# A change to a kernel

A Trainium2 kernel in Tile for eight cores. Each change is traced through the code before it is run; then its result is given, and at the end why.

## The inputs

From the reference program:

~~~python
D_MODEL = 1024
BATCH = 1
SEQ = 512
DEPTH = 1
PLE_DIM = 256
SB_HEADS = 8
SB_HEAD_DIM = 64
SB_BLOCK = 128
RET_HEADS = 8
RET_QK_DIM = 64
RET_V_DIM = 128
RET_CHUNK = 128
ROPE_BASE = 10000.0
D_FF = 2816
CONV_WIDTH = 3
EPS = 1e-6
SB_W = SB_HEADS * SB_HEAD_DIM
RET_QK_W = RET_HEADS * RET_QK_DIM
RET_V_W = RET_HEADS * RET_V_DIM
IN_SPLITS = (SB_W, SB_W, SB_W, RET_QK_W, RET_QK_W, RET_V_W, RET_V_W, D_MODEL, D_MODEL)
D_IN = SB_W * 3 + RET_QK_W * 2 + RET_V_W * 2 + D_MODEL * 2
kernel_name = "hybrid_stickbreak_retention_convglu_ple"
_drawn_inputs = setup_float32
def setup_float32(seed: int = 0) -> dict:
    key = jax.random.key(0)
    ks = jax.random.split(key, 20)
    def nrm(k, shape, fan_in):
        return jax.random.normal(k, shape, jnp.float32) * (fan_in ** -0.5)
    def gain(k, shape):
        return 1.0 + 0.1 * jax.random.normal(k, shape, jnp.float32)
    L = DEPTH
    return {
        "x": jax.random.normal(ks[0], (BATCH, SEQ, D_MODEL), jnp.float32),
        "p": jax.random.normal(ks[1], (DEPTH, BATCH, SEQ, PLE_DIM), jnp.float32),
        "g_mix": gain(ks[2], (L, D_MODEL)),
        "w_in": nrm(ks[3], (L, D_MODEL, D_IN), D_MODEL),
        "sb_q_gain": gain(ks[4], (L, SB_HEADS, SB_HEAD_DIM)),
        "sb_k_gain": gain(ks[5], (L, SB_HEADS, SB_HEAD_DIM)),
        "ret_norm_gain": gain(ks[6], (L, RET_HEADS, RET_V_DIM)),
        "w_branch_sb": nrm(ks[7], (L, SB_W, D_MODEL), SB_W),
        "w_branch_ret": nrm(ks[8], (L, RET_V_W, D_MODEL), RET_V_W),
        "w_out": nrm(ks[9], (L, D_MODEL, D_MODEL), D_MODEL),
        "g_ffn": gain(ks[10], (L, D_MODEL)),
        "w_up": nrm(ks[11], (L, D_MODEL, 2 * D_FF), D_MODEL),
        "conv_w": nrm(ks[12], (L, CONV_WIDTH, D_FF), CONV_WIDTH),
        "conv_b": 0.02 * jax.random.normal(ks[13], (L, D_FF), jnp.float32),
        "w_down": nrm(ks[14], (L, D_FF, D_MODEL), D_FF),
        "g_ple": gain(ks[15], (L, D_MODEL)),
        "w_ple_gate": nrm(ks[16], (L, D_MODEL, D_MODEL), D_MODEL),
        "w_ple_proj": nrm(ks[17], (L, PLE_DIM, D_MODEL), PLE_DIM),
    }
def setup_float32(seed=0):
    import zlib
    import numpy as np
    out = dict(_drawn_inputs(seed))
    spreads = {}
    factors = {'sb_q_gain': 3.773, 'sb_k_gain': 3.613, 'conv_b': 6.035, 'g_ple': 3.797}
    for name, (base, spread) in spreads.items():
        noise = np.random.default_rng([zlib.crc32(name.encode()), seed]).standard_normal(out[name].shape)
        drawn = base * np.exp(spread * noise) if base else spread * noise
        out[name] = __import__('jax').numpy.asarray(drawn.astype(out[name].dtype))
    for name, factor in factors.items():
        out[name] = (out[name] * factor).astype(out[name].dtype)
    return out
def setup_inputs():
    return {k: jnp.asarray(v).astype(jnp.bfloat16) for k, v in setup_float32(0).items()}
~~~

## The kernel

This version passes the check below. Parts that the changes do not touch are left out, as marked.

~~~python
import contextlib
import numpy as np
import ml_dtypes
from concourse import mybir
import concourse.bass as bass
from concourse.libnrt import PhysicalAddress, get_dma_mask_from_physical, logical_to_physical_core_id
G = [list(range(8))]
AF = mybir.ActivationFunctionType
OP = mybir.AluOpType
BF = mybir.dt.bfloat16
F32 = mybir.dt.float32
I32 = mybir.dt.int32
EPS = 1e-6
def input_shard_spec():
    return {}
def _rot():
    half = 32
    inv = 10000.0 ** (-np.arange(half) * 2.0 / 64)
    t = np.arange(512)
    ang = (t[None, :].astype(np.float32) * inv[:, None].astype(np.float32)).astype(np.float64)
    cos, sin = np.cos(ang), np.sin(ang)
    tab = np.zeros((8, 128, 2, 512))
# ... lines 23 to 32 left out
def kernel(tc, ins, outs):
# ... lines 34 to 40 left out
    ENG = mybir.EngineType
    with tc.sbuf_pool(name="sb", bufs=1) as P, tc.sbuf_pool(name="wk", bufs=1) as W, tc.psum_pool(
        name="ps", bufs=1
    ) as PS, tc.manual_schedule(engines={ENG.PE, ENG.Activation, ENG.DVE, ENG.Pool, ENG.SP}):
        def psum(n, bank, shape=(128, 512), dt=F32):
            return PS.tile(list(shape), dt, name=n, tag=f"bank{bank}")
        def after(dma, inst):
            tc.add_manual_dep(
                dma.ins, inst.ins.name,
                mybir.DependencyInfo(mybir.DependencyClass.Sync, mybir.DependencyReason.DATA),
                reason="load order",
            )
        r_gt = P.tile([128, 8, 2, 64], BF, name="r_gt")
        r_yr = P.tile([128, 8, 64], BF, name="r_yr")
        r_ys = P.tile([128, 9, 64], BF, name="r_ys")
        NP = 4
        r_h = [P.tile([128, 8, 2, 64], BF, name=f"r_h{a}") for a in range(NP)]
        r_rs = P.tile([128, 8, 64], F32, name="r_rs")
        r_d = [P.tile([128, 8, n_, 32], BF, name=f"r_d{i}") for i, n_ in enumerate((8, 4, 4))]
        r_o = P.tile([128, 2, 8, 256], BF, name="r_o")
        shared = [r_gt, r_yr, r_ys, *r_h, r_rs, *r_d, r_o]
        with contextlib.ExitStack() as stack:
            nsem = [0]
            def send(o, s, wait=None, **kw):
                i = nsem[0]
                cc = ccs[0]
                inc = cc.remote_dma_broadcast_einops(o, s, remote_sem=cc.sems[i], **kw)
                if wait is not None:
                    cc.wait_inc(cc.sems[i], inc, acquire=[wait])
                    nsem[0] += 1
                return inc
            gmr = P.tile([8, 128], BF, name="gmr")
            vec = P.tile([18, 128], BF, name="vec")
            cvb = P.tile([4, 352], BF, name="cvb")
            nc.scalar.preload_act_table_set("natural_log_exp_and_others")
            nc.scalar.dma_start(out=gmr[:], in_=ins["g_mix"][0].rearrange("(a b) -> a b", b=128))
            xt = P.tile([128, 4, 1024], BF, name="xt", tag="xt")
            for i in range(4):
                nc.sync.dma_start(out=xt[:, i, :], in_=x[i * 128:(i + 1) * 128, :])
            wqk = P.tile([128, 8, 128], BF, name="wqk")
            nc.sync.dma_start(out=wqk[:, :, 0:64], in_=wi[:, :, ds(pid * 64, 64)])
            nc.sync.dma_start(out=wqk[:, :, 64:128], in_=wi[:, :, ds(pid * 64 + 512, 64)])
            wqr = P.tile([128, 8, 128], BF, name="wqr")
            nc.sync.dma_start(out=wqr[:, :, 0:64], in_=wi[:, :, ds(pid * 64 + 1536, 64)])
            nc.sync.dma_start(out=wqr[:, :, 64:128], in_=wi[:, :, ds(pid * 64 + 2048, 64)])
            wv = P.tile([128, 8, 192], BF, name="wv")
            nc.sync.dma_start(out=wv[:, :, 64:192], in_=wi[:, :, ds(pid * 128 + 2560, 128)])
            nc.sync.dma_start(out=wv[:, :, 0:64], in_=wi[:, :, ds(pid * 64 + 1024, 64)])
            rot = P.tile([128, 2, 512], BF, name="rot")
            nc.sync.dma_start(out=rot[:].rearrange("p a b -> p (a b)"), in_=r_dram[ds(pid * 128, 128), :])
            wg = P.tile([128, 8, 128], BF, name="wg")
            nc.sync.dma_start(out=wg[:], in_=wi[:, :, ds(pid * 128 + 3584, 128)])
            xm = P.tile([64, 1024], BF, name="xm")
            nc.sync.dma_start(out=xm[:], in_=x[ds(pid * 64, 64), :])
            pm = P.tile([64, 256], BF, name="pm")
            nc.sync.dma_start(out=pm[:], in_=ins["p"][0, 0][ds(pid * 64, 64), :])
            wgt = P.tile([128, 8, 256], BF, name="wgt")
            nc.sync.dma_start(out=wgt[:], in_=wi[:, :, ds(pid * 256 + 4608, 256)])
            wbr = P.tile([128, 8, 1024], BF, name="wbr", tag="wbr")
# ... lines 100 to 102 left out
            wbs = P.tile([128, 4, 1024], BF, name="wbs", tag="wbs")
# ... lines 104 to 106 left out
            wo = P.tile([128, 8, 1024], BF, name="wo")
            wo_d = ins["w_out"][0].rearrange("(k p) c -> p k c", p=128)
            def oload(i):
                return nc.sync.dma_start(out=wo[:, :, i * 256:i * 256 + 256], in_=wo_d[:, :, i * 256:i * 256 + 256])
            for i in range(3):
                oload(i)
            zt = P.tile([128, 512], BF, name="zt")
            nc.vector.memset(zt[:], 0.0)
            eps = P.tile([128, 1], F32, name="eps")
            nc.vector.memset(eps[:], EPS)
            half = P.tile([128, 1], F32, name="half")
            nc.vector.memset(half[:], -0.5)
            ident = P.tile([128, 128], BF, name="ident")
            def select(t, val, op, fill, sg=1):
                nc.gpsimd.memset(t[:], val)
                nc.gpsimd.affine_select(
                    out=t[:], in_=t[:], compare_op=op, fill=fill, base=0, pattern=[[-sg, 128]], channel_multiplier=sg,
                )
            def const(n):
                return P.tile([128, 128], BF, name=n)
            select(ident, 1.0, OP.is_equal, 0.0)
            nc.gpsimd.dma_start(out=vec[16:17, 0:64], in_=ins["sb_q_gain"][0][ds(pid, 1), :])
            nc.gpsimd.dma_start(out=vec[16:17, 64:128], in_=ins["sb_k_gain"][0][ds(pid, 1), :])
            nc.gpsimd.dma_start(out=vec[17:18, :], in_=ins["ret_norm_gain"][0][ds(pid, 1), :])
            nc.gpsimd.dma_start(out=vec[0:8, :], in_=ins["g_ffn"][0].rearrange("(a b) -> a b", b=128))
            nc.gpsimd.dma_start(out=vec[8:16, :], in_=ins["g_ple"][0].rearrange("(a b) -> a b", b=128))
            c_blk, c_mneg, c_tri, c_nid, c_cm, c_perm = [const("c" + n) for n in ("blk", "mneg", "tri", "nid", "cm", "perm")]
            c_none, c_o128, c_o1024 = [const("c" + n) for n in ("none", "o128", "o1024")]
# ... lines 135 to 145 left out
            for r_, c_ in ((32, 0), (0, 32), (96, 64), (64, 96)):
                nc.gpsimd.tensor_copy(c_perm[r_:r_ + 32, c_:c_ + 32], ident[r_:r_ + 32, r_:r_ + 32])
            nc.gpsimd.dma_start(out=cvb[0:3, :], in_=ins["conv_w"][0][:, ds(pid * 352, 352)])
            nc.gpsimd.dma_start(out=cvb[3:4, :], in_=ins["conv_b"][:, ds(pid * 352, 352)])
            abt = []
            for b in range(3):
                ab = W.tile([128, 514], BF, name="ab", bufs=3)
                nc.gpsimd.memset(ab[:, 0:2], 0.0)
                abt.append(ab)
            nc.gpsimd.memset(r_o[:], 0.0)
            cc = stack.enter_context(
                tc.collective(replica_groups=G, shared_outs=[t[:] for t in shared], sems=15)
# ... lines 158 to 160 left out
            for _ in range(5):
                nc.tensor.matmul(wm[:], lhsT=zt[:, 0:128], rhs=zt[:], start=True, stop=True)
            hT = P.tile([128, 8, 512], BF, name="hT", tag="hT")
            vp = psum("vp", 1, (128, 64), BF)
            nc.tensor.transpose(vp[:, 0:8], gmr[:], ident[0:8, 0:8])
            gm = P.tile([128, 8], F32, name="gm")
            nc.vector.tensor_copy(gm[:], vp[:, 0:8])
            ss4 = P.tile([128, 4], F32, name="ss4")
            def sumsq(i):
                junk = W.tile([128, 1024], BF, name="junk", bufs=2)
                nc.scalar.activation(junk[:], xt[:, i, :], AF.Square, accum_out=ss4[:, i:i + 1])
            def tr(i, hf):
                tp = psum("tp", (2 + i * 2 + hf) % 8, (128, 512), BF)
                for k in range(4):
                    kk = hf * 4 + k
                    nc.tensor.transpose(tp[:, k * 128:k * 128 + 128], xt[:, i, kk * 128:kk * 128 + 128], ident[:])
                if i >= 2 and hf == 1:
                    for k in range(4):
                        nc.scalar.mul(hT[:, 4 + k, i * 128:i * 128 + 128], tp[:, k * 128:k * 128 + 128], gm[:, 4 + k:5 + k])
                else:
                    nc.vector.tensor_tensor(
                        out=hT[:, hf * 4:hf * 4 + 4, i * 128:i * 128 + 128],
# ... lines 183 to 194 left out
            junk = W.tile([128, 1024], BF, name="junk", bufs=2)
            nc.vector.tensor_tensor_reduce(
                out=junk[:], in0=xt[:, 3, :], in1=xt[:, 3, :], scale=1.0, scalar=0.0,
                op0=OP.mult, op1=OP.add, accum_out=ss4[:, 3:4],
            )
            def projk(t, w, lo, hi, ks):
                for k in ks:
                    nc.tensor.matmul(t[0:hi - lo, :], lhsT=w[:, k, lo:hi], rhs=hT[:, k, :], start=(k == 0), stop=(k == 7))
            def projh(t, w, hf):
                for k in range(8):
                    nc.tensor.matmul(t[:, hf * 256:hf * 256 + 256], lhsT=w[:, k, :], rhs=hT[:, k, hf * 256:hf * 256 + 256], start=(k == 0), stop=(k == 7))
# ... lines 206 to 208 left out
            ln4 = P.tile([128, 4], F32, name="ln4")
            r4 = P.tile([128, 4], F32, name="r4")
            nc.scalar.activation(ln4[:], ss4[:], AF.Ln, bias=eps[:], scale=1.0 / 1024)
            nc.scalar.activation(r4[:], ln4[:], AF.Exp, scale=-0.5)
            e4 = P.tile([128, 4], BF, name="e4")
            nc.vector.tensor_scalar(out=e4[:], in0=ss4[:], scalar1=EPS / 1024, scalar2=EPS * EPS, op0=OP.mult, op1=OP.add)
            rhi = P.tile([128, 4], BF, name="rhi")
            nc.vector.tensor_copy(rhi[:], r4[:])
            sq = W.tile([128, 512], BF, name="sq")
# ... lines 218 to 223 left out
            rb = P.tile([128, 512], F32, name="rb")
# ... lines 225 to 229 left out
            lnq = W.tile([128, 512], F32, name="lnq", tag="ln")
            nc.scalar.activation(lnq[:], msq[:], AF.Ln)
            rsq = W.tile([128, 512], F32, name="rsq", tag="rs")
            nc.scalar.activation(rsq[:], lnq[:], AF.Exp, scale=-0.5)
            projh(p_qr, wqr, 1)
            pq = W.tile([128, 512], BF, name="pq")
            t1 = W.tile([128, 512], BF, name="t1")
            t2 = W.tile([128, 512], BF, name="t2")
# ... lines 238 to 240 left out
            vv = P.tile([128, 4, 192], BF, name="vv")
            pvs = [psum("pv", 7), None]
            def vproj(t):
                for k in range(8):
                    nc.tensor.matmul(
                        pvs[t // 2][:, (t % 2) * 192:(t % 2) * 192 + 192], lhsT=hT[:, k, t * 128:t * 128 + 128], rhs=wv[:, k, :],
                        start=(k == 0), stop=(k == 7),
                    )
            def vevac(i2):
                nc.vector.tensor_tensor(
                    out=vv[:, i2 * 2:i2 * 2 + 2, :], in0=pvs[i2][:, 0:384].rearrange("p (a b) -> p a b", a=2),
                    in1=r4[:, i2 * 2:i2 * 2 + 2].unsqueeze(2).to_broadcast([128, 2, 192]), op=OP.mult,
                )
# ... lines 254 to 257 left out
            vt = P.tile([128, 18], F32, name="vt")
            nc.vector.tensor_copy(vt[:], vp2[:, 0:18])
            g_ffn, g_ple = vt[:, 0:8], vt[:, 8:16]
            qkg = P.tile([128, 2], F32, name="qkg")
# ... lines 262 to 269 left out
            rq = P.tile([64, 512], BF, name="rq")
            rk = P.tile([64, 512], BF, name="rk")
# ... lines 272 to 274 left out
            qn = P.tile([64, 512], BF, name="qn")
            kn = P.tile([64, 512], BF, name="kn")
# ... lines 277 to 279 left out
            S = P.tile([128, 4, 512], BF, name="S")
# ... lines 281 to 294 left out
            def zmm(j):
                _, a, b = segs[j]
                nc.tensor.matmul(zb[j][:, a:b], lhsT=kn[:, j * 128:j * 128 + 128], rhs=qn[:, 128 * j:], start=True, stop=False)
                nc.tensor.matmul(zb[j][:, a:a + 128], lhsT=ident[:], rhs=c_mneg[:], start=False, stop=True)
# ... lines 299 to 303 left out
            sqr = W.tile([128, 512], BF, name="sqr", tag="sq")
# ... lines 305 to 310 left out
            lnr = W.tile([128, 512], F32, name="lnr", tag="ln")
            nc.scalar.activation(lnr[:], msr[:], AF.Ln, bias=eps[:])
            rsr = W.tile([128, 512], F32, name="rsr", tag="rs")
            nc.scalar.activation(rsr[:], lnr[:], AF.Exp, scale=-0.5)
            nc.scalar.preload_act_table_set("softplus")
            yn = W.tile([128, 512], BF, name="yn", tag="t2")
            rg5 = P.tile([128, 1], F32, name="rg5")
            nc.vector.tensor_scalar(out=rg5[:], in0=vt[:, 17:18], scalar1=0.5, scalar2=None, op0=OP.mult)
            g05 = P.tile([128, 8], F32, name="g05")
            nc.vector.tensor_scalar(out=g05[:], in0=g_ffn, scalar1=0.5, scalar2=None, op0=OP.mult)
            nc.vector.scalar_tensor_tensor(out=yn[:], in0=yr[:], scalar=rg5[:], in1=rsr[:], op0=OP.mult, op1=OP.mult)
            gr = W.tile([128, 512], BF, name="gr")
            nc.vector.tensor_tensor(out=gr[:], in0=p_g[:], in1=rb[:], op=OP.mult)
            spt = [P.tile([128, 512], BF, name="sp0"), P.tile([128, 384], BF, name="sp1"), P.tile([128, 384], BF, name="sp2")]
            snt = [P.tile([128, 512], BF, name="sn0"), P.tile([128, 384], BF, name="sn1"), P.tile([128, 384], BF, name="sn2")]
# ... lines 326 to 333 left out
            gts = [W.tile([128, 512], BF, name="gts", bufs=2) for _ in range(2)]
# ... lines 335 to 338 left out
            A = P.tile([128, 4, 512], BF, name="A")
            wps = {}
            def wmm(j):
                n = 512 - 128 * j
                w_ = wps[j] = psum("w", (0, 4, 6, 5)[j])
                nc.tensor.matmul(w_[:, 0:n], lhsT=c_nid[:], rhs=sof(snt, j, 0, n), start=True, stop=False)
                nc.tensor.matmul(w_[:, 0:n], lhsT=c_tri[:], rhs=sof(spt, j, 0, n), start=False, stop=(j == 3))
                for j2 in range(j + 1, 4):
                    o = 128 * (j2 - j)
                    nc.tensor.matmul(w_[:, o:n], lhsT=c_none[:], rhs=sof(spt, j2, 0, n - o), start=False, stop=(j2 == 3))
            for j in (3, 2, 1, 0):
                wmm(j)
            thg = W.tile([128, 512], BF, name="thg", tag="pq")
            nc.scalar.activation(thg[:], gr[:], AF.Tanh, scale=0.5)
            gsl = W.tile([128, 512], BF, name="gsl", tag="t1")
            nc.vector.scalar_tensor_tensor(out=gsl[:], in0=thg[:], scalar=1.0, in1=gr[:], op0=OP.add, op1=OP.mult)
            s_yr = P.tile([128, 8, 64], BF, name="s_yr")
# ... lines 356 to 359 left out
            s_gt = P.tile([128, 2, 8, 64], BF, name="s_gt")
# ... lines 361 to 364 left out
            for k in range(8):
                nc.tensor.transpose(pxm[:, k, :], xm[:, k * 128:k * 128 + 128], ident[0:64, 0:64])
            pcv = psum("pcv", 3, (128, 12), BF)
            for i, (lo, hi) in enumerate(((0, 128), (128, 256), (256, 352))):
                nc.tensor.transpose(pcv[0:hi - lo, i * 4:i * 4 + 4], cvb[:, lo:hi], ident[0:4, 0:4])
            ppt = psum("ppt", 2, (128, 2, 64), BF)
            for k in range(2):
                nc.tensor.transpose(ppt[:, k, :], pm[:, k * 128:k * 128 + 128], ident[0:64, 0:64])
            cvt = P.tile([128, 12], F32, name="cvt")
            nc.vector.tensor_copy(cvt[:, 0:8], pcv[:, 0:8])
            nc.vector.tensor_copy(cvt[0:96, 8:12], pcv[0:96, 8:12])
            pT = P.tile([128, 2, 64], BF, name="pT")
            nc.vector.tensor_copy(pT[:], ppt[:])
            ysb = psum("ysb", 1)
            for j in range(4):
                nc.tensor.matmul(ysb[0:64, 128 * j:], lhsT=vv[:, j, 0:64], rhs=A[:, j, 128 * j:], start=(j == 0), stop=(j == 3))
            s_ys = P.tile([64, 8, 64], BF, name="s_ys")
# ... lines 382 to 387 left out
            xTm = P.tile([128, 8, 64], F32, name="xTm")
            xTg = P.tile([128, 8, 64], F32, name="xTg")
            nc.vector.tensor_copy(xTm[:], pxm[:])
            nc.gpsimd.tensor_tensor(out=xTg[:], in0=xTm[:], in1=g_ffn.unsqueeze(2).to_broadcast([128, 8, 64]), op=OP.mult)
            wup_d = ins["w_up"][0].rearrange("(k p) c -> p k c", p=128)
            wa = P.tile([128, 8, 352], BF, name="wa")
            wu = P.tile([128, 8, 352], BF, name="wu")
            def wload(w_, off, i):
                return nc.sync.dma_start(out=w_[:, i * 4:i * 4 + 4, :], in_=wup_d[:, i * 4:i * 4 + 4, ds(pid * 352 + off, 352)])
            wload(wa, 0, 0)
            wload(wa, 0, 1)
            gtv = r_gt[:].rearrange("p r b f -> p (r b) f")
            mr = W.tile([128, 8, 64], BF, name="mr", tag="ln")
            msb = W.tile([128, 8, 64], BF, name="msb", tag="rs")
            mg = W.tile([128, 8, 64], BF, name="mg")
            def branch(t, w_, src, n_k, c0, gw):
                for c in range(gw):
                    cc_ = c0 + c
                    for k in range(n_k):
                        nc.tensor.matmul(t[:, c, :], lhsT=w_[:, k, cc_ * 128:cc_ * 128 + 128], rhs=src(k), start=(k == 0), stop=(k == n_k - 1))
            for g_ in range(2):
                pb = psum("pbr", (2, 3)[g_], (128, 4, 64))
                branch(pb, wbr, lambda k: r_yr[:, k, :], 8, g_ * 4, 4)
                h = slice(g_ * 4, g_ * 4 + 4)
                nc.vector.scalar_tensor_tensor(out=mr[:, h], in0=gtv[:, 8 + g_ * 4:12 + g_ * 4, :], scalar=1.0, in1=pb[:], op0=OP.add, op1=OP.mult)
            pbs = []
            for i in range(4):
                pbs.append(psum("pbs", (7, 5, 6, 3)[i], (128, 2, 64)))
                branch(pbs[i], wbs, lambda k: r_ys[:, 2 * k + 1, :], 4, i * 2, 2)
            def m1(i):
                h = slice(i * 2, i * 2 + 2)
                nc.vector.scalar_tensor_tensor(out=msb[:, h], in0=gtv[:, h], scalar=1.0, in1=pbs[i][:], op0=OP.add, op1=OP.mult)
            def m2(a, b):
                h = slice(a * 2, b * 2)
                nc.vector.tensor_tensor(out=mg[:, h], in0=msb[:, h], in1=mr[:, h], op=OP.add)
            m1(0)
            m1(1)
# ... lines 425 to 428 left out
            s_h = P.tile([128, 8, 64], BF, name="s_h")
            x2T = P.tile([128, 8, 64], F32, name="x2T")
            sq2 = W.tile([128, 8, 64], BF, name="sq2")
            nc.scalar.preload_act_table_set("natural_log_exp_and_others")
            for q in range(4):
# ... lines 434 to 439 left out
                for c in range(2):
                    cc_ = q * 2 + c
                    nc.vector.scalar_tensor_tensor(out=s_h[:, cc_, :], in0=po[:, c, :], scalar=g05[:, cc_:cc_ + 1], in1=xTg[:, cc_, :], op0=OP.mult, op1=OP.add)
                send(r_h[q][:], s_h[:, h, :], r_h[q][:], repeat="R p c f -> S p R c f")
                l_x2 = nc.vector.scalar_tensor_tensor(out=x2T[:, h], in0=po[:], scalar=0.5, in1=xTm[:, h], op0=OP.mult, op1=OP.add)
                nc.scalar.activation(sq2[:, h], x2T[:, h], AF.Square)
            after(wload(wu, 2816, 0), l_x2)
            blks = [(0, 128), (128, 256), (256, 352)]
            pu = {}
            def up(nm, b, ps_):
                if (nm, b) not in pu:
                    pu[nm, b] = psum(f"up_{nm}{b}", {"a0": 3, "a1": 7, "a2": 5, "u0": 4, "u1": 0, "u2": 1}[f"{nm}{b}"], (128, 8, 64))
                w = wa if nm == "a" else wu
                lo, hi = blks[b]
                for q in ps_:
                    for k in (2 * q, 2 * q + 1):
                        nc.tensor.matmul(pu[nm, b][0:hi - lo], lhsT=w[:, k, lo:hi], rhs=r_h[q][:, :, k % 2, :], start=(k == 0), stop=(k == 7))
            for b in range(3):
                up("a", b, [0])
            pm2 = psum("pm2", 6)
            for k in range(8):
                nc.tensor.matmul(pm2[:, 0:64], lhsT=c_o1024[:], rhs=sq2[:, k, :], start=(k == 0), stop=(k == 7))
            ln2 = W.tile([128, 64], F32, name="ln2")
            nc.scalar.activation(ln2[:], pm2[:, 0:64], AF.Ln, bias=eps[:])
            s_rs = P.tile([128, 64], F32, name="s_rs")
            l_rs = nc.scalar.activation(s_rs[:], ln2[:], AF.Exp, scale=-0.5)
            send(r_rs[:], s_rs[:], r_rs[:], repeat="R p f -> S p R f")
            after(wload(wu, 2816, 1), l_rs)
            nc.scalar.preload_act_table_set("gelu_apprx_tanh_and_others")
            for b in range(3):
                up("a", b, [1])
            rsv = r_rs[:].rearrange("p a b -> p (a b)")
            ges = []
            wd = P.tile([128, 3, 1024], BF, name="wd")
            wpp = P.tile([128, 2, 1024], BF, name="wpp", tag="xt")
            wpg = P.tile([128, 8, 1024], BF, name="wpg", tag="wbr")
            act = []
            def conv(b):
                n = blks[b][1] - blks[b][0]
                ab, c0 = abt[b], W.tile([128, 512], F32, name="c0", bufs=3)
                wcol = lambda j: cvt[0:n, b * 4 + j:b * 4 + j + 1]
                first = nc.vector.tensor_tensor(out=ab[0:n, 2:], in0=pu["a", b][0:n].rearrange("p a b -> p (a b)"), in1=rsv[0:n], op=OP.mult)
                nc.scalar.mul(c0[0:n], ab[0:n, 2:514], wcol(2))
                return first, c0, wcol, n
            def conv2(b, c0, wcol, n):
                ab = abt[b]
                nc.vector.scalar_tensor_tensor(out=c0[0:n], in0=ab[0:n, 1:513], scalar=wcol(1), in1=c0[0:n], op0=OP.mult, op1=OP.add)
                nc.vector.scalar_tensor_tensor(out=c0[0:n], in0=ab[0:n, 0:512], scalar=wcol(0), in1=c0[0:n], op0=OP.mult, op1=OP.add)
                ge = c0
                nc.scalar.activation(ge[0:n], c0[0:n], AF.Gelu_apprx_tanh, bias=wcol(3))
                nc.gpsimd.tensor_tensor(out=ge[0:n], in0=ge[0:n], in1=rsv[0:n], op=OP.mult)
                ges.append(ge)
            def gate_u(b):
                n = blks[b][1] - blks[b][0]
                at = P.tile([128, 512], BF, name=f"act{b}")
                nc.vector.tensor_tensor(out=at[0:n], in0=ges[b][0:n], in1=pu["u", b][0:n].rearrange("p a b -> p (a b)"), op=OP.mult)
                act.append(at)
            cs = {}
            for b in range(3):
                up("a", b, [2, 3])
            cs[0] = conv(0)
            after(nc.sync.dma_start(
                out=wd[:, 0:2, :],
                in_=ins["w_down"][0][ds(pid * 352, 256), :].rearrange("(k p) c -> p k c", p=128),
            ), cs[0][0])
            nc.sync.dma_start(out=wd[0:96, 2, :], in_=ins["w_down"][0][ds(pid * 352 + 256, 96), :])
            nc.sync.dma_start(out=wpp[:], in_=ins["w_ple_proj"][0].rearrange("(k p) c -> p k c", p=128))
            wpg_d = ins["w_ple_gate"][0].rearrange("(k p) c -> p k c", p=128)
            for i in range(4):
                nc.sync.dma_start(out=wpg[:, i * 2:i * 2 + 2, :], in_=wpg_d[:, i * 2:i * 2 + 2, :])
            up("u", 0, range(4))
            cs[1] = conv(1)
            conv2(0, *cs[0][1:])
            cs[2] = conv(2)
            conv2(1, *cs[1][1:])
            up("u", 1, range(4))
            conv2(2, *cs[2][1:])
            gate_u(0)
            up("u", 2, range(4))
            gate_u(1)
            gate_u(2)
            pps = P.tile([128, 2, 256], BF, name="pps")
            gp32 = P.tile([128, 8], F32, name="gp32")
            nc.vector.tensor_scalar(out=gp32[:], in0=g_ple, scalar1=1.0 / 32, scalar2=None, op0=OP.mult)
            x3T = P.tile([128, 2, 8, 32], F32, name="x3T")
            x3g = P.tile([128, 2, 8, 32], BF, name="x3g")
            x3h = P.tile([128, 2, 8, 32], BF, name="x3h")
            x3l = P.tile([128, 2, 8, 32], BF, name="x3l")
            sq3 = P.tile([128, 2, 8, 32], BF, name="sq3")
            sda = P.tile([128, 2, 8, 8, 32], BF, name="sda", tag="hT")
            th = P.tile([128, 2, 256], BF, name="th")
            xp = P.tile([128, 2, 256], F32, name="xp")
            qd = P.tile([128, 2, 256], BF, name="qd")
            s_o = P.tile([128, 2, 256], BF, name="s_o")
            pds = {}
            def down(hf, c, ks):
                if (hf, c) not in pds:
                    pds[hf, c] = psum("pd", (3, 7, 5, 6, 4, 0, 1, 2)[c], (128, 256))
                for b in ks:
                    n = blks[b][1] - blks[b][0]
                    nc.tensor.matmul(
                        pds[hf, c][:], lhsT=wd[0:n, b, c * 128:c * 128 + 128],
                        rhs=act[b][0:n].rearrange("p (s f) -> p s f", s=8)[:, :, hf * 32:hf * 32 + 32],
                        start=(b == 0), stop=(b == 2),
                    )
            def evac(hf, c):
                src = pds[hf, c][:].rearrange("p (s f) -> p s f", s=8)
                if c % 2 == 0:
                    nc.scalar.copy(sda[:, hf, :, c, :], src)
                else:
                    nc.vector.tensor_copy(sda[:, hf, :, c, :], src)
            def exchange(i, hf, c0, c1):
                send(r_d[i][:], sda[:, hf, :, c0:c1, :], r_d[i][:], rearrange="R p S c f -> S p R c f")
            def qt(t, cq):
                return t[cq * 32:cq * 32 + 32]
            def gather(i, hf, c0, c1, bank):
                ps_ = psum("psum_q", bank)
                n = (c1 - c0) * 32
                for r in range(8):
                    nc.tensor.matmul(ps_[:, 0:n], lhsT=ident[:], rhs=r_d[i][:, r, :, :].rearrange("p c f -> p (c f)"), start=(r == 0), stop=(r == 7))
                s = (slice(None), hf, slice(c0, c1))
                nc.vector.tensor_tensor(out=x3T[s], in0=ps_[:, 0:n].rearrange("p (c f) -> p c f", f=32), in1=x2T[:, c0:c1, hf * 32:hf * 32 + 32], op=OP.add)
                nc.vector.tensor_tensor(out=x3g[s], in0=x3T[s], in1=gp32[:, c0:c1].unsqueeze(2).to_broadcast([128, c1 - c0, 32]), op=OP.mult)
                nc.scalar.activation(sq3[s], x3T[s], AF.Square)
            def hilo(hf, c0, c1):
                s = (slice(None), hf, slice(c0, c1))
                nc.scalar.copy(x3h[s], x3T[s])
                nc.gpsimd.tensor_tensor(out=x3l[s], in0=x3T[s], in1=x3h[s], op=OP.subtract)
            pg = [None, None]
            pms, pt = [None, None], [None, None]
            def msum(hf):
                pms[hf] = psum("pms", (2, 3)[hf], (128, 1))
                for cq in range(4):
                    for k in range(8):
                        nc.tensor.matmul(qt(pms[hf], cq), lhsT=sq3[:, hf, k, :], rhs=c_o1024[:, 0:1], start=(k == 0), stop=(k == 7))
            def ple(hf, ks):
                if pg[hf] is None:
                    pg[hf] = psum("pg", (6, 4)[hf], (128, 256))
                for k in ks:
                    for cq in range(4):
                        nc.tensor.matmul(qt(pg[hf], cq), lhsT=x3g[:, hf, k, :], rhs=wpg[:, k, cq * 256:cq * 256 + 256], start=(k == 0), stop=(k == 7))
            def tok(hf):
                pt[hf] = psum("pt", (0, 1)[hf], (128, 256))
                for o in range(2):
                    for cq in range(4):
                        oo = qt(pt[hf], cq)[:, o * 128:o * 128 + 128]
                        nc.tensor.matmul(oo, lhsT=x3h[:, hf, cq * 2 + o, :], rhs=ident[:], start=True, stop=False)
                        nc.tensor.matmul(oo, lhsT=x3l[:, hf, cq * 2 + o, :], rhs=ident[:], start=False, stop=True)
            def newton(hf):
                y0 = W.tile([128, 1], F32, name="y0", bufs=2)
                nc.vector.tensor_scalar(out=y0[:], in0=pms[hf][:], scalar1=EPS, scalar2=None, op0=OP.add)
                nc.gpsimd.tensor_tensor(out=y0[:], in0=y0[:], in1=half[:], op=OP.pow)
                nc.gpsimd.tensor_scalar(out=y0[:], in0=y0[:], scalar1=16.0, scalar2=None, op0=OP.mult)
                nc.scalar.activation(th[:, hf], pg[hf][:], AF.Tanh, scale=y0[:, 0:1])
                yield
                yield
                yield
            def xpart(hf):
                nc.vector.tensor_tensor(out=xp[:, hf], in0=pps[:, hf], in1=pt[hf][:], op=OP.add)
            def gated(hf):
                nc.vector.tensor_tensor(out=qd[:, hf], in0=th[:, hf], in1=pps[:, hf], op=OP.mult)
            def final(hf):
                nc.vector.tensor_tensor(out=s_o[:, hf], in0=qd[:, hf], in1=xp[:, hf], op=OP.add)
            for c in range(4):
                down(0, c, [0, 1])
            ppp = psum("ppp", 2)
            for hf in range(2):
                for k in range(2):
                    for cq in range(4):
                        nc.tensor.matmul(
                            qt(ppp, cq)[:, hf * 256:hf * 256 + 256], lhsT=pT[:, k, hf * 32:hf * 32 + 32],
                            rhs=wpp[:, k, cq * 256:cq * 256 + 256], start=(k == 0), stop=(k == 1),
                        )
            nc.scalar.mul(pps[:].rearrange("p a b -> p (a b)"), ppp[:], 0.5)
            for c in range(8):
                down(0, c, [2] if c < 4 else [0, 1, 2])
                evac(0, c)
            exchange(0, 0, 0, 8)
            for c in range(8):
                down(1, c, [0, 1, 2])
                evac(1, c)
                if c == 3:
                    exchange(1, 1, 0, 4)
            exchange(2, 1, 4, 8)
            gather(0, 0, 0, 8, 3)
            hilo(0, 0, 8)
            gather(1, 1, 0, 4, 7)
            hilo(1, 0, 4)
            ple(0, range(4))
            msum(0)
            na, nb = newton(0), newton(1)
            ple(0, range(4, 8))
            for _ in range(3):
                next(na)
            gather(2, 1, 4, 8, 5)
            hilo(1, 4, 8)
            tok(0)
            xpart(0)
            msum(1)
            ple(1, range(8))
            tok(1)
            next(nb)
            gated(0)
            next(nb)
            final(0)
            next(nb)
            xpart(1)
            gated(1)
            final(1)
            pieces = [(0, 0, 128), (1, 0, 64), (1, 64, 128)]
            so_sem = [cc.sems[nsem[0] + i] for i in range(3)]
# ... lines 651 to 664 left out
            for hf in range(2):
                for cq in range(4):
                    (nc.sync, nc.scalar)[cq % 2].dma_start(out=ov[hf, cq], in_=r_o[cq * 32:cq * 32 + 32, hf])
~~~

## The check

Each version is built for the chip and then run in the instruction-level simulator with its race detector on. The run must end, and the outputs must be finite and agree with the reference within bounds. A version can fail by a data race, a semaphore race, a deadlock, NaN or inf, wrong values, a read of memory that it has not written, or a refusal by the build. The simulator fills memory that was never written with NaN and refuses most reads of bytes that still belong to an earlier tile. Tile gives a tile its slot at its first write; tiles of one tag take their slots in the order in which the code first writes them, while other ready work may be reordered; a deadlock over slots is found when the kernel is built.

## Change 1, to the kernel above

~~~diff
--- before.py
+++ after.py
@@ -114,8 +114,8 @@
             nc.vector.memset(zt[:], 0.0)
             eps = P.tile([128, 1], F32, name="eps")
             nc.vector.memset(eps[:], EPS)
-            half = P.tile([128, 1], F32, name="half")
-            nc.vector.memset(half[:], -0.5)
+            mhalf = P.tile([128, 1], F32, name="mhalf")
+            nc.vector.memset(mhalf[:], -0.5)
             ident = P.tile([128, 128], BF, name="ident")
             def select(t, val, op, fill, sg=1):
                 nc.gpsimd.memset(t[:], val)
@@ -446,16 +446,30 @@
             after(wload(wu, 2816, 0), l_x2)
             blks = [(0, 128), (128, 256), (256, 352)]
             pu = {}
-            def up(nm, b, ps_):
-                if (nm, b) not in pu:
-                    pu[nm, b] = psum(f"up_{nm}{b}", {"a0": 3, "a1": 7, "a2": 5, "u0": 4, "u1": 0, "u2": 1}[f"{nm}{b}"], (128, 8, 64))
-                w = wa if nm == "a" else wu
-                lo, hi = blks[b]
-                for q in ps_:
-                    for k in (2 * q, 2 * q + 1):
-                        nc.tensor.matmul(pu[nm, b][0:hi - lo], lhsT=w[:, k, lo:hi], rhs=r_h[q][:, :, k % 2, :], start=(k == 0), stop=(k == 7))
-            for b in range(3):
-                up("a", b, [0])
+            def bank(nm):
+                if nm not in pu:
+                    n = 256 if nm == "y" else 512
+                    pu[nm] = psum(f"up_{nm}", {"a0": 3, "a1": 7, "x": 5, "u0": 4, "u1": 0, "y": 1}[nm], (128, n // 64, 64))
+                return pu[nm]
+            def up(nm, ps_):
+                t, w, (lo, hi) = bank(nm), wa if nm[0] == "a" else wu, blks[int(nm[1])]
+                for k in ks_of(ps_):
+                    nc.tensor.matmul(t[:], lhsT=w[:, k, lo:hi], rhs=r_h[k // 2][:, :, k % 2, :], start=(k == 0), stop=(k == 7))
+            def ks_of(ps_):
+                return [2 * q + i for q in ps_ for i in range(2)]
+            def up_x(ps_):
+                t = bank("x")
+                for k in ks_of(ps_):
+                    for i in range(4):
+                        w = wa[:, k, 256 + i * 32:288 + i * 32] if i < 3 else wu[:, k, 320:352]
+                        nc.tensor.matmul(t[i * 32:i * 32 + 32], lhsT=w, rhs=r_h[k // 2][:, :, k % 2, :], start=(k == 0), stop=(k == 7))
+            def up_y():
+                t = bank("y")
+                for k in range(8):
+                    for i in range(2):
+                        nc.tensor.matmul(t[i * 64:i * 64 + 64], lhsT=wu[:, k, 256:320], rhs=r_h[k // 2][:, i * 4:i * 4 + 4, k % 2, :], start=(k == 0), stop=(k == 7))
+            up("a0", [0])
+            up("a1", [0])
             pm2 = psum("pm2", 6)
             for k in range(8):
                 nc.tensor.matmul(pm2[:, 0:64], lhsT=c_o1024[:], rhs=sq2[:, k, :], start=(k == 0), stop=(k == 7))
@@ -466,65 +480,69 @@
             send(r_rs[:], s_rs[:], r_rs[:], repeat="R p f -> S p R f")
             after(wload(wu, 2816, 1), l_rs)
             nc.scalar.preload_act_table_set("gelu_apprx_tanh_and_others")
-            for b in range(3):
-                up("a", b, [1])
+            up("a0", [1, 2, 3])
+            up("a1", [1, 2, 3])
             rsv = r_rs[:].rearrange("p a b -> p (a b)")
-            ges = []
             wd = P.tile([128, 3, 1024], BF, name="wd")
             wpp = P.tile([128, 2, 1024], BF, name="wpp", tag="xt")
             wpg = P.tile([128, 8, 1024], BF, name="wpg", tag="wbr")
-            act = []
+            act = [P.tile([128, 512], BF, name=f"act{b}") for b in range(3)]
+            c0s = [W.tile([128, 512], F32, name="c0", bufs=3) for _ in range(3)]
+            def rows(b):
+                return blks[b][1] - blks[b][0]
+            def wcol(b, j):
+                return cvt[0:rows(b), b * 4 + j:b * 4 + j + 1]
+            def flat(t):
+                return t.rearrange("p a b -> p (a b)")
             def conv(b):
-                n = blks[b][1] - blks[b][0]
-                ab, c0 = abt[b], W.tile([128, 512], F32, name="c0", bufs=3)
-                wcol = lambda j: cvt[0:n, b * 4 + j:b * 4 + j + 1]
-                first = nc.vector.tensor_tensor(out=ab[0:n, 2:], in0=pu["a", b][0:n].rearrange("p a b -> p (a b)"), in1=rsv[0:n], op=OP.mult)
-                nc.scalar.mul(c0[0:n], ab[0:n, 2:514], wcol(2))
-                return first, c0, wcol, n
-            def conv2(b, c0, wcol, n):
-                ab = abt[b]
-                nc.vector.scalar_tensor_tensor(out=c0[0:n], in0=ab[0:n, 1:513], scalar=wcol(1), in1=c0[0:n], op0=OP.mult, op1=OP.add)
-                nc.vector.scalar_tensor_tensor(out=c0[0:n], in0=ab[0:n, 0:512], scalar=wcol(0), in1=c0[0:n], op0=OP.mult, op1=OP.add)
-                ge = c0
-                nc.scalar.activation(ge[0:n], c0[0:n], AF.Gelu_apprx_tanh, bias=wcol(3))
-                nc.gpsimd.tensor_tensor(out=ge[0:n], in0=ge[0:n], in1=rsv[0:n], op=OP.mult)
-                ges.append(ge)
-            def gate_u(b):
-                n = blks[b][1] - blks[b][0]
-                at = P.tile([128, 512], BF, name=f"act{b}")
-                nc.vector.tensor_tensor(out=at[0:n], in0=ges[b][0:n], in1=pu["u", b][0:n].rearrange("p a b -> p (a b)"), op=OP.mult)
-                act.append(at)
-            cs = {}
-            for b in range(3):
-                up("a", b, [2, 3])
-            cs[0] = conv(0)
+                n, src = rows(b), pu[("a0", "a1", "x")[b]]
+                first = nc.vector.tensor_tensor(out=abt[b][0:n, 2:], in0=flat(src[0:n]), in1=rsv[0:n], op=OP.mult)
+                nc.scalar.mul(c0s[b][0:n], abt[b][0:n, 2:514], wcol(b, 2))
+                return first
+            def tap(eng, b, j):
+                n = rows(b)
+                eng.scalar_tensor_tensor(out=c0s[b][0:n], in0=abt[b][0:n, j:j + 512], scalar=wcol(b, j), in1=c0s[b][0:n], op0=OP.mult, op1=OP.add)
+            def gelu(b):
+                n = rows(b)
+                nc.scalar.activation(c0s[b][0:n], c0s[b][0:n], AF.Gelu_apprx_tanh, bias=wcol(b, 3))
+            def gate(out_, ge, u):
+                nc.vector.tensor_tensor(out=out_, in0=ge, in1=flat(u), op=OP.mult)
+            l_ab = conv(0)
             after(nc.sync.dma_start(
                 out=wd[:, 0:2, :],
                 in_=ins["w_down"][0][ds(pid * 352, 256), :].rearrange("(k p) c -> p k c", p=128),
-            ), cs[0][0])
+            ), l_ab)
             nc.sync.dma_start(out=wd[0:96, 2, :], in_=ins["w_down"][0][ds(pid * 352 + 256, 96), :])
             nc.sync.dma_start(out=wpp[:], in_=ins["w_ple_proj"][0].rearrange("(k p) c -> p k c", p=128))
             wpg_d = ins["w_ple_gate"][0].rearrange("(k p) c -> p k c", p=128)
             for i in range(4):
                 nc.sync.dma_start(out=wpg[:, i * 2:i * 2 + 2, :], in_=wpg_d[:, i * 2:i * 2 + 2, :])
-            up("u", 0, range(4))
-            cs[1] = conv(1)
-            conv2(0, *cs[0][1:])
-            cs[2] = conv(2)
-            conv2(1, *cs[1][1:])
-            up("u", 1, range(4))
-            conv2(2, *cs[2][1:])
-            gate_u(0)
-            up("u", 2, range(4))
-            gate_u(1)
-            gate_u(2)
+            up_x(range(4))
+            conv(1)
+            tap(nc.vector, 0, 1)
+            tap(nc.gpsimd, 1, 1)
+            tap(nc.vector, 0, 0)
+            gelu(0)
+            up("u0", range(4))
+            conv(2)
+            tap(nc.gpsimd, 2, 1)
+            tap(nc.vector, 1, 0)
+            gelu(1)
+            up("u1", range(4))
+            gate(act[0][:], c0s[0][:], pu["u0"][:])
+            tap(nc.vector, 2, 0)
+            gelu(2)
+            up_y()
+            gate(act[1][:], c0s[1][:], pu["u1"][:])
+            gate(act[2][64:96], c0s[2][64:96], pu["x"][96:128])
+            for i in range(2):
+                gate(act[2][0:64, i * 256:i * 256 + 256], c0s[2][0:64, i * 256:i * 256 + 256], pu["y"][i * 64:i * 64 + 64])
             pps = P.tile([128, 2, 256], BF, name="pps")
             gp32 = P.tile([128, 8], F32, name="gp32")
             nc.vector.tensor_scalar(out=gp32[:], in0=g_ple, scalar1=1.0 / 32, scalar2=None, op0=OP.mult)
             x3T = P.tile([128, 2, 8, 32], F32, name="x3T")
             x3g = P.tile([128, 2, 8, 32], BF, name="x3g")
             x3h = P.tile([128, 2, 8, 32], BF, name="x3h")
-            x3l = P.tile([128, 2, 8, 32], BF, name="x3l")
             sq3 = P.tile([128, 2, 8, 32], BF, name="sq3")
             sda = P.tile([128, 2, 8, 8, 32], BF, name="sda", tag="hT")
             th = P.tile([128, 2, 256], BF, name="th")
@@ -534,7 +552,7 @@
             pds = {}
             def down(hf, c, ks):
                 if (hf, c) not in pds:
-                    pds[hf, c] = psum("pd", (3, 7, 5, 6, 4, 0, 1, 2)[c], (128, 256))
+                    pds[hf, c] = psum("pd", (3, 7, 6, 2, 4, 0, 5, 1)[c], (128, 256))
                 for b in ks:
                     n = blks[b][1] - blks[b][0]
                     nc.tensor.matmul(
@@ -543,11 +561,10 @@
                         start=(b == 0), stop=(b == 2),
                     )
             def evac(hf, c):
-                src = pds[hf, c][:].rearrange("p (s f) -> p s f", s=8)
-                if c % 2 == 0:
-                    nc.scalar.copy(sda[:, hf, :, c, :], src)
-                else:
-                    nc.vector.tensor_copy(sda[:, hf, :, c, :], src)
+                nc.vector.tensor_tensor(
+                    out=sda[:, hf, :, c, :], in0=pds[hf, c][:].rearrange("p (s f) -> p s f", s=8),
+                    in1=r_rs[:, :, hf * 32:hf * 32 + 32], op=OP.mult,
+                )
             def exchange(i, hf, c0, c1):
                 send(r_d[i][:], sda[:, hf, :, c0:c1, :], r_d[i][:], rearrange="R p S c f -> S p R c f")
             def qt(t, cq):
@@ -561,56 +578,45 @@
                 nc.vector.tensor_tensor(out=x3T[s], in0=ps_[:, 0:n].rearrange("p (c f) -> p c f", f=32), in1=x2T[:, c0:c1, hf * 32:hf * 32 + 32], op=OP.add)
                 nc.vector.tensor_tensor(out=x3g[s], in0=x3T[s], in1=gp32[:, c0:c1].unsqueeze(2).to_broadcast([128, c1 - c0, 32]), op=OP.mult)
                 nc.scalar.activation(sq3[s], x3T[s], AF.Square)
-            def hilo(hf, c0, c1):
+            def low(hf, c0, c1):
                 s = (slice(None), hf, slice(c0, c1))
                 nc.scalar.copy(x3h[s], x3T[s])
-                nc.gpsimd.tensor_tensor(out=x3l[s], in0=x3T[s], in1=x3h[s], op=OP.subtract)
             pg = [None, None]
             pms, pt = [None, None], [None, None]
             def msum(hf):
-                pms[hf] = psum("pms", (2, 3)[hf], (128, 1))
+                pms[hf] = psum("pms", (5, 1)[hf], (128, 1))
                 for cq in range(4):
                     for k in range(8):
                         nc.tensor.matmul(qt(pms[hf], cq), lhsT=sq3[:, hf, k, :], rhs=c_o1024[:, 0:1], start=(k == 0), stop=(k == 7))
             def ple(hf, ks):
                 if pg[hf] is None:
-                    pg[hf] = psum("pg", (6, 4)[hf], (128, 256))
+                    pg[hf] = psum("pg", (4, 0)[hf], (128, 256))
                 for k in ks:
                     for cq in range(4):
                         nc.tensor.matmul(qt(pg[hf], cq), lhsT=x3g[:, hf, k, :], rhs=wpg[:, k, cq * 256:cq * 256 + 256], start=(k == 0), stop=(k == 7))
             def tok(hf):
-                pt[hf] = psum("pt", (0, 1)[hf], (128, 256))
+                pt[hf] = psum("pt", (3, 7)[hf], (128, 256))
                 for o in range(2):
                     for cq in range(4):
                         oo = qt(pt[hf], cq)[:, o * 128:o * 128 + 128]
-                        nc.tensor.matmul(oo, lhsT=x3h[:, hf, cq * 2 + o, :], rhs=ident[:], start=True, stop=False)
-                        nc.tensor.matmul(oo, lhsT=x3l[:, hf, cq * 2 + o, :], rhs=ident[:], start=False, stop=True)
-            def newton(hf):
-                y0 = W.tile([128, 1], F32, name="y0", bufs=2)
-                nc.vector.tensor_scalar(out=y0[:], in0=pms[hf][:], scalar1=EPS, scalar2=None, op0=OP.add)
-                nc.gpsimd.tensor_tensor(out=y0[:], in0=y0[:], in1=half[:], op=OP.pow)
-                nc.gpsimd.tensor_scalar(out=y0[:], in0=y0[:], scalar1=16.0, scalar2=None, op0=OP.mult)
-                nc.scalar.activation(th[:, hf], pg[hf][:], AF.Tanh, scale=y0[:, 0:1])
-                yield
-                yield
-                yield
+                        nc.tensor.matmul(oo, lhsT=x3h[:, hf, cq * 2 + o, :], rhs=ident[:], start=True, stop=True)
+            rn = [None, None]
+            def rnorm(hf):
+                ms = W.tile([128, 1], F32, name="ms", bufs=2)
+                nc.vector.tensor_scalar(out=ms[:], in0=pms[hf][:], scalar1=EPS, scalar2=1.0 / 256, op0=OP.add, op1=OP.mult)
+                rn[hf] = W.tile([128, 1], F32, name="rn", bufs=2)
+                nc.gpsimd.tensor_tensor(out=rn[hf][:], in0=ms[:], in1=mhalf[:], op=OP.pow)
+            def tanh(hf):
+                nc.scalar.activation(th[:, hf], pg[hf][:], AF.Tanh, scale=rn[hf][:, 0:1])
             def xpart(hf):
                 nc.vector.tensor_tensor(out=xp[:, hf], in0=pps[:, hf], in1=pt[hf][:], op=OP.add)
             def gated(hf):
                 nc.vector.tensor_tensor(out=qd[:, hf], in0=th[:, hf], in1=pps[:, hf], op=OP.mult)
             def final(hf):
                 nc.vector.tensor_tensor(out=s_o[:, hf], in0=qd[:, hf], in1=xp[:, hf], op=OP.add)
-            for c in range(4):
-                down(0, c, [0, 1])
-            ppp = psum("ppp", 2)
-            for hf in range(2):
-                for k in range(2):
-                    for cq in range(4):
-                        nc.tensor.matmul(
-                            qt(ppp, cq)[:, hf * 256:hf * 256 + 256], lhsT=pT[:, k, hf * 32:hf * 32 + 32],
-                            rhs=wpp[:, k, cq * 256:cq * 256 + 256], start=(k == 0), stop=(k == 1),
-                        )
-            nc.scalar.mul(pps[:].rearrange("p a b -> p (a b)"), ppp[:], 0.5)
+            for b in (0, 1):
+                for c in range(4):
+                    down(0, c, [b])
             for c in range(8):
                 down(0, c, [2] if c < 4 else [0, 1, 2])
                 evac(0, c)
@@ -622,28 +628,34 @@
                     exchange(1, 1, 0, 4)
             exchange(2, 1, 4, 8)
             gather(0, 0, 0, 8, 3)
-            hilo(0, 0, 8)
+            low(0, 0, 8)
+            ppp = psum("ppp", 6)
+            for hf in range(2):
+                for k in range(2):
+                    for cq in range(4):
+                        nc.tensor.matmul(
+                            qt(ppp, cq)[:, hf * 256:hf * 256 + 256], lhsT=pT[:, k, hf * 32:hf * 32 + 32],
+                            rhs=wpp[:, k, cq * 256:cq * 256 + 256], start=(k == 0), stop=(k == 1),
+                        )
+            nc.scalar.mul(pps[:].rearrange("p a b -> p (a b)"), ppp[:], 0.5)
             gather(1, 1, 0, 4, 7)
-            hilo(1, 0, 4)
-            ple(0, range(4))
+            low(1, 0, 4)
             msum(0)
-            na, nb = newton(0), newton(1)
-            ple(0, range(4, 8))
-            for _ in range(3):
-                next(na)
-            gather(2, 1, 4, 8, 5)
-            hilo(1, 4, 8)
+            rnorm(0)
+            gather(2, 1, 4, 8, 2)
+            ple(0, range(8))
             tok(0)
             xpart(0)
+            tanh(0)
+            gated(0)
+            final(0)
             msum(1)
+            rnorm(1)
+            low(1, 4, 8)
+            tok(1)
             ple(1, range(8))
-            tok(1)
-            next(nb)
-            gated(0)
-            next(nb)
-            final(0)
-            next(nb)
             xpart(1)
+            tanh(1)
             gated(1)
             final(1)
             pieces = [(0, 0, 128), (1, 0, 64), (1, 64, 128)]
~~~

### Trace

1. Hunks in order.
   - `half` becomes `mhalf`, same shape and value.
   - `up` is split into `up` (a0, a1, u0, u1), `up_x` (bank 5, four 32-partition strips) and `up_y` (bank 1, two 64-partition strips).
   - `conv`, `tap`, `gelu` and `gate` replace `conv`, `conv2` and `gate_u`. Two taps go to GpSimd, and the multiply by `rsv` leaves the gate.
   - `x3l` goes.
   - `pd` banks become (3, 7, 6, 2, 4, 0, 5, 1).
   - `evac` becomes a Vector multiply by `r_rs`.
   - `hilo` becomes `low`. Banks of `pms`, `pg`, `pt` and `ppp` change. `tok` has one matmul, and `newton` becomes `rnorm` plus `tanh`.
   - The tail calls are reordered.

2. Names. `mhalf` is written by `nc.vector.memset(mhalf[:], -0.5)` and read in `rnorm`. The printed readers of `half`, `x3l`, `ges` and `cs` are all removed with them. The `half` inside `_rot` is a local. Lines 651 to 664 and 434 to 439 are left out, and nothing printed suggests they use the removed names. `bank` as a function does not disturb `psum(n, bank, ...)` or `gather(..., bank)`, where it is a parameter.

3. Does `up_x` put the right columns in the right strips?
   - For i = 0, `w = wa[:, k, 256:288]` goes to `t[0:32]`. For i = 2 it is 320:352 to `t[64:96]`. For i = 3 it is `wu[:, k, 320:352]` to `t[96:128]`.
   - Each rhs is `r_h[k // 2][:, :, k % 2, :]`, [128, 8, 64], so 512 columns, one bank. With k = 7 it is `r_h[3]`, slot 1, as in the old loop.
   - The a part of block 2 lands on partitions 0 to 95, which `conv(2)` reads with `src[0:n]`, n = 96.

4. Do four interleaved accumulation groups in bank 5 clear one another? At k = 0 each has `start=True`. The Trainium skill's PSUM page says the zero region is the bank times the quadrants written, and that groups in different quadrants of one bank are independent. Each strip is exactly one quadrant, so no partial sum is lost. All use K = 128, hence no differing row tiles.

5. `up_y`: lhsT `wu[:, k, 256:320]` has 64 columns. For i = 0 the rhs is sources 0:4, giving 256 columns on partitions 0 to 63; for i = 1, sources 4:8 on partitions 64 to 127. The tile is (128, 4, 64), so the output [64, 4, 64] matches, and the quadrants are again disjoint. `wu` needs both loads. The second waits for `l_rs`, whose chain is `pm2`, Ln, Exp, and the `pm2` matmuls stand on PE before `up_x`. No circle.

6. Gate of block 2. u columns 320:352 are local rows 64 to 95: `gate(act[2][64:96], c0s[2][64:96], pu["x"][96:128])`, shapes [32, 512] each. Rows 0 to 63 come from y, halves i * 256, and tokens are source * 64 + f, so sources 4 to 7 are columns 256 to 511. Together act[2][0:96] is fully written before `down` reads `act[2][0:n]`.
   Is the operand mix legal? in0 is SBUF at 64 and in1 PSUM at 96; for i = 1, SBUF at 0 and PSUM at 64. The vector page's refusal compares SBUF inputs, and its hang clause needs two SBUF tensor inputs. Here there is one SBUF and one PSUM input. The case is outside both.

7. The conv chain. For b = 1: `conv(1)` writes abt[1], ACT writes c0s[1], GpSimd does tap j = 1, Vector tap j = 0, then gelu. Each updates c0s[1] in place across engines; the waits for these dependencies come from Tile. Slots: three `c0` tiles, bufs=3, first written in order 0, 1, 2. `abt[b][0:n, j:j + 512]` with j = 1 reads 1 to 512 of 514.
   Engine orders: Vector conv0, conv1, tap(0,1), tap(0,0), conv2, tap(1,0), gate0, tap(2,0), gate1, three gates; ACT mul0, mul1, gelu0, mul2, gelu1, gelu2; GpSimd tap(1,1), tap(2,1); PE a0, a1, x, u0, u1, y. Every consumer follows its producer in a consistent order, so there is no cycle.

8. Is `nc.gpsimd.scalar_tensor_tensor` legal? Operands are abt (bf16 SBUF), cvt (fp32 SBUF [n, 1]) and c0s (fp32 SBUF). No PSUM is touched, which is the engine's stated ban. The Trainium skill does not say whether this form exists on that engine. That remains a risk without a line against it.

9. Scaling moved. Formerly ge * rs * u; now the gate gives ge * u, and `evac` multiplies by `r_rs[:, :, hf * 32:hf * 32 + 32]`. `down` sums over features only, so a per-token factor commutes. pd columns are (s f) with s of 8 and f of 32, matching [128, 8, 32]. Are all 128 partitions of `r_rs` equal? It comes from `c_o1024` as lhsT over all partitions, broadcast by `send`; the old code already used it as a per-token value on every row. Values agree. The last read of `r_rs` is later now, but nothing printed writes it again.

10. PSUM slots with one buffer per bank: does any new tile precede an access to the old one?
    - pd(0): bank 3 after a0 (conv0), 7 after a1 (conv1), 6 after pm2 (Ln), 2 after earlier tiles, 4 after u0 (gate0), 0 after u1 (gate1), 5 after x (conv2 and the gate on 96:128), 1 after y (two gates). All those readers are emitted earlier.
    - pd(1, c) follows evac(0, c).
    - Then psum_q 3, ppp 6, psum_q 7, pms 5, psum_q 2, pg 4, pt 3, pms 1, pt 7, pg 0. Bank 3 for pt(0) follows gather 0's Vector read, and 7 for pt(1) follows gather 1's. The rest follow evac(1, c).
    No tile is accessed after its successor's first write.

11. Tail order. PE: gather0, ppp, gather1, msum0, gather2, ple0, tok0, msum1, tok1, ple1. ACT: square0, low0, pps, square1, low1, square2, tanh0, low(1,4,8), tanh1. tok(1) reads x3h for all c after `low(1, 4, 8)`; that copy stands behind tanh0, which needs ple0 and rn[0]; ple0 and the msum0 behind rn[0] are both ahead of tok(1) on PE. `pps` is written before xpart(0). msum(1) reads sq3 from gathers 1 and 2. No loop forms.

12. `rnorm`: ((ms + EPS) / 256)^-0.5 = 16 * (ms + EPS)^-0.5, the old factor. With `gp32` at 1/32 the tanh argument stays half. `ms` and `rn` have bufs=2 and two uses each.

13. Does dropping `x3l` break the values? x3 reaches the output through bf16 `x3h`, relative error about 2^-9, and the output `s_o` is itself bf16. One extra rounding of the same size as the output's own; norm and gate still use x3T in fp32 before bf16 `x3g`. This is small beside usual bounds.

14. Space: `x3l` (1 KiB per partition) leaves; a few [128, 1] tiles arrive. Growth is negative or tiny.

15. Weighing. No race, slot cycle or unwritten read follows from the printed lines. The riskiest new access is the read of `pu["x"][96:128]` against SBUF rows 64:96, closed by the `up_x` write of i = 3 and by there being only one SBUF input. What remains open is the GpSimd form in step 8 and the extra rounding in step 13. The forecast is a pass.

Verdict before the run: it passes the check (chance of passing: 80 in 100).

### Result

The version was refused by the build.

~~~text
ValueError: I-889: Engine Pool is invalid for TensorScalarPtr instruction. Must be DVE. A scalar_tensor_tensor runs only on the Vector engine (DVE), and the compiler refuses the program. Use nc.vector.scalar_tensor_tensor
~~~

## Trying a fix

Step 8 left this risk open, and message I-889 settles it: `tap(nc.gpsimd, 1, 1)` and `tap(nc.gpsimd, 2, 1)` issue `eng.scalar_tensor_tensor`, built as TensorScalarPtr, on Pool, where it must be DVE. Both calls need `nc.vector`, as the other taps have; no other printed Pool call has this form.

~~~diff
--- before.py
+++ after.py
@@ -521,10 +521,10 @@
             conv(1)
             tap(nc.vector, 0, 1)
-            tap(nc.gpsimd, 1, 1)
+            tap(nc.vector, 1, 1)
             tap(nc.vector, 0, 0)
             gelu(0)
             up("u0", range(4))
             conv(2)
-            tap(nc.gpsimd, 2, 1)
+            tap(nc.vector, 2, 1)
             tap(nc.vector, 1, 0)
             gelu(1)
~~~

All six taps now run on Vector, the engine that the message demands. Each moved tap follows its own `conv`, whose ACT multiply stands before every `gelu` that needs this tap or one behind it on Vector (mul1 before gelu0, mul2 before gelu1), so no circle forms. No tile or byte is added. A second fault could still show, in the strips of banks 5 and 1, in the gate with PSUM at 96 against SBUF at 64, or in the rounding without `x3l`; the trace speaks against each. Chance of passing: 83 in 100.

The patched version passed the check.

The run confirms that the build accepts both taps on `nc.vector` and that the rest of the change passes the check; no run tested another hunk alone, and the patched version was not run on a chip. The patch cures the fault and adds no explicit order. It gives up the part of the change that put two of the six taps on GpSimd.

## Why change 1 failed

The rule that decides the case comes from the message: a scalar_tensor_tensor runs only on the Vector engine. Where its operands lie does not matter; `abt`, `cvt` and `c0s` are all in SBUF, so the ban on PSUM is not involved. Before the change these lines were safe because `conv2` issued both of its taps as `nc.vector.scalar_tensor_tensor`, with no engine to choose.

On a chip. The build refuses this version, so no program exists and nothing reaches a chip.

The trace in hindsight. Step 8 went wrong. It put the right question, "Is `nc.gpsimd.scalar_tensor_tensor` legal?", checked memory spaces, and left the form as "a risk without a line against it"; step 15 then forecast a pass, at 80 in 100. A missing ban was taken as near-permission. The printed code gave a sign: every `scalar_tensor_tensor` printed in the kernel before the change stands on `nc.vector`, while its Pool arithmetic uses `tensor_tensor`, and `newton` uses `nc.gpsimd.tensor_scalar` with an immediate. The Trainium skill's page on VectorE also names `scalar_tensor_tensor` among the instructions whose SBUF inputs the compiler back end compares. That is evidence, not the rule itself.

Step 7 lists `tap(1,1)` and `tap(2,1)` in GpSimd's order without asking whether the engine takes them. The lines that the other steps judge on banks, strips, scaling and `rnorm`, and the rounding from dropping `x3l` in step 13, are all in the patched version, which passed as a whole.

To carry over. When a change moves an instruction to another engine, check that this form exists on that engine, apart from where its operands lie. A scalar_tensor_tensor is Vector only; a helper that takes the engine as a parameter, as `tap` does, hides that choice at the call.
